# A change to a kernel

A Trainium2 kernel in raw Bass. Each change is traced through the code before it is run; then its result is given, and at the end why.

## The inputs

From the reference program:

~~~python
D_MODEL = 1024
BATCH = 1
SEQ = 256
DEPTH = 2
N_MIXERS = 2
N_HEADS = 16
HEAD_DIM = D_MODEL // N_HEADS
MOBA_BLOCK = 256
MOBA_TOPK = 3
Q_CHUNK = 32
ROPE_THETA = 10000.0
CONV_WIDTH = 3
D_FF = 2816
RMS_EPS = 1e-6
NEG_INF = -1e30
N_CONV_LAYERS = (DEPTH + 1) // 2
N_ATTN_LAYERS = DEPTH // 2
POOL_WINDOWS = (2, 4, 8, 16)
POOL_GROUP = D_MODEL // 8
POOL_WIDTH = POOL_GROUP * len(POOL_WINDOWS)
SSM_D_INNER = D_MODEL
SSM_HEAD_DIM = 64
SSM_HEADS = SSM_D_INNER // SSM_HEAD_DIM
SSM_GROUPS = 2
SSM_STATE = 128
SSM_CONV = 4
SSM_CHUNK = 128
SSM_CONV_DIM = SSM_D_INNER + 2 * SSM_GROUPS * SSM_STATE
EVEN_IN = POOL_WIDTH + SSM_D_INNER + SSM_CONV_DIM + SSM_HEADS
EVEN_MIX = POOL_WIDTH + SSM_D_INNER
FOX_HEADS = 8
FOX_HEAD_DIM = 64
FOX_WIDTH = FOX_HEADS * FOX_HEAD_DIM
MLA_HEADS = 8
MLA_NOPE = 64
MLA_ROPE = 32
MLA_V = 64
MLA_Q_RANK = 512
MLA_KV_RANK = 256
ODD_IN = 3 * FOX_WIDTH + FOX_HEADS + MLA_Q_RANK + MLA_KV_RANK + MLA_ROPE
ATTN_BLOCK = 128
LN_EPS = 1e-5
def setup_inputs(seed=0):
    out = dict(first_inputs(seed))
    for name, value in second_inputs(seed + 1).items():
        if name != "x":
            out[name + "_2"] = value
    return out
def setup_inputs(seed=0):
    import zlib
    import numpy as np
    out = dict(_drawn_inputs(seed))
    spreads = {}
    factors = {'ffn_norm': 3.149,
     'pool_scale_2': 3.271,
     'conv_b_2': 8.0,
     'q_norm_w_2': 8.0,
     'kv_norm_w_2': 8.0,
     'fgate_b_2': 36.136}
    for name, (base, spread) in spreads.items():
        noise = np.random.default_rng([zlib.crc32(name.encode()), seed]).standard_normal(out[name].shape)
        drawn = base * np.exp(spread * noise) if base else spread * noise
        out[name] = __import__('jax').numpy.asarray(drawn.astype(out[name].dtype))
    for name, factor in factors.items():
        out[name] = (out[name] * factor).astype(out[name].dtype)
    return out
~~~

## The kernel

This version passes the check below. Parts that the changes do not touch are left out, as marked.

~~~python
import itertools
from contextlib import ExitStack
import numpy as np
import concourse.bass as bass
from concourse import mybir
F32 = mybir.dt.float32
F32R = mybir.dt.float32r
ACT = mybir.ActivationFunctionType
ALU = mybir.AluOpType
AX_X = mybir.AxisListType.X
D, S, FF = 1024, 256, 2816
CW = 2048
# ... lines 13 to 16 left out
    def f(stage, name, layer, c0, n=256, pad=None):
# ... lines 18 to 37 left out
        for part in range(3):
# ... lines 39 to 65 left out
CHUNKS = {}
for _i, _p in enumerate(PLAN):
    CHUNKS.setdefault(_p[0], []).append(_i)
PER = {stage: PLAN[c[0]][6] for stage, c in CHUNKS.items()}
KTS = {stage: len(c) * PER[stage] for stage, c in CHUNKS.items()}
HEADED = ("ffn0", "ffn1", "ffn2", "ffn3")
LAST = {stage: 3 if stage == "down3" else 2 for stage in PER}
# ... lines 73 to 83 left out
CST = {}
# ... lines 85 to 89 left out
NCST = _n
# ... lines 91 to 113 left out
ALPHA = float((2 * 2) ** 0.25)
# ... lines 115 to 154 left out
def mixed_steps(text, f_stage, b):
    steps, stage = [], None
    for word in text.split():
# ... lines 158 to 161 left out
        elif word == "+":
            steps.append(("pump",))
        elif word in ("+h", "+l"):
            steps.append(({"+h": "pump_hi", "+l": "pump_lo"}[word],))
        elif word == "head":
            steps += head_steps(stage, b - 1)
        elif word == "headturn":
            steps.append(("headturn", stage, 1))
        elif word == "end":
            steps += [s for s in end_steps(stage, b) if s not in steps]
        elif name == "t":
            steps.append(("t", stage) + numbers)
        elif name in ("e", "g"):
            steps.append(("part", stage, 0, "eg".index(name)) + numbers)
        elif name == "f":
            steps.append(("f", f_stage) + numbers)
        else:
            steps.append((name,) + numbers)
    return steps
def end_steps(stage, b):
    kts = range(KTS[stage] - LAST[stage] * PER[stage], KTS[stage])
    out = []
    if 5 <= b < 8:
        for t, j in ((0, 0), (0, 1), (1, 0)):
            out += [("part", stage, t, j, kt) for kt in kts] + [("add", b, t, j)]
            if (t, j) == (0, 1):
                out += [("mean", b, 0), ("centre", b, 0, 0), ("centre", b, 0, 1), ("stats", b, 0)]
# ... lines 189 to 219 stand in the diff
    out += [("pump",), ("pump",)] + [("lsq", 0, 0)] * (h == "cq")
    out += [("t", stage, kt, 1) for kt in range(4)] + [("pump",)]
    if h in HEADED:
        out.append(("headturn", h, 0))
    out += [("t", stage, kt, 1) for kt in range(4, 8)]
    if h in HEADED:
        out.append(("evict", h, 1))
    elif h == "z0":
        out += [("dtin", 1), ("zsilu", 0, 1)]
    return out + [("pump_lo",)]
def ffn_steps(q, b):
# ... lines 231 to 244 left out
    for kt in range(22 - 2 * LAST[f"down{q}"]):
        out += [("t", f"down{q}", kt, 0), ("t", f"down{q}", kt, 1)] + [("pump",)] * (kt % 2)
    return out + end_steps(f"down{q}", b)
def all_steps():
    out = [("warmup", WARM_START), ("turn0", 0, 0), ("turn0", 0, 1), ("full", 0, 0), ("turn0", 1, 0),
           ("turn0", 1, 1), ("full", 1, 0), ("first", 0), ("full", 0, 1), ("full", 1, 1), ("square", 0), ("square", 1),
           ("first", 1), ("turned0", 0, 1), ("turned0", 1, 1), ("whi", 0), ("rest", 0, 0, 1), ("rest", 0, 1, 1), ("wlo", 0),
# ... lines 252 to 261 left out
    for kt in range(4):
# ... lines 263 to 271 left out
    return out
STEPS = all_steps()
def counted(kind):
    return {s: n + 1 for n, s in enumerate(x for x in STEPS if x[0] == kind)}
def releases(s):
    if s[0] == "t":
        _, stage, kt, t = s
        return kt % PER[stage] == PER[stage] - 1 and t == 1 or stage in ("uq", "ukv") and t == 0 and kt == KTS[stage] - 1
    if s[0] == "lo":
        return s[2] == 7
# ... lines 282 to 287 stand in the diff
F_AT = {(s[1], s[2]): n + 1 for n, s in enumerate(
    x for x in STEPS if x[0] == "f" and x[3] == (0 if PLAN[f_chunk(x[1], x[2])][5] == 128 else 1))}
EVEN_RING = [s[0] + ".".join(map(str, s[1:] or (0,))) for s in STEPS if s[0] in (
    "mix", "ends", "btok", "cb", "xtok", "decay", "state", "ysum", "yoff", "yt")]
HEAD_AT = {stage: 2 * n + 2 for n, stage in enumerate(s[1] for s in STEPS if s[0] == "headturn" and s[2])}
ROPE_AT, CROSS_AT, ACROSS_AT = counted("rope"), counted("cross"), counted("across")
VALUED = [s[1] for s in STEPS if s[0] == "p"]
def valued_from(last):
    n = VALUED.index(last)
    return VALUED[n - 1] + 1 if n else 0
def valued_at(head):
    return 1 + sum(last < head for last in VALUED)
def t_end(stage):
    return T_AT["t", stage, KTS[stage] - 1, 1]
END_STAGE = {1: "sc_out", 2: "down0", 3: "moba_out", 4: "down1", 5: "even_out", 6: "down2", 7: "odd_out", 8: "down3"}
class Seq:
    def __init__(self, eng, sem):
        self.eng, self.sem, self.n, self.past = eng, sem, 0, {}
    def wait_ge(self, sem, value):
        if self.past.get(sem.name, 0) < value:
            self.past[sem.name] = value
            self.eng.wait_ge(sem, value)
    def own(self, instruction):
        instruction.then_inc(self.sem, 1)
        self.n += 1
    def settle(self):
        self.wait_ge(self.sem, self.n)
class Area:
    def __init__(self, nc, at, limit, names):
        self.nc, self.at, self.limit, self.names = nc, at, limit, names
    def take(self, shape, dt=F32):
# ... lines 319 to 321 left out
        t = self.nc.alloc_sbuf_tensor_at(f"t{next(self.names)}", shape, dt, offset=self.at)
        self.at += (n + 31) // 32 * 32
        assert self.at <= self.limit, (self.at, self.limit)
# ... lines 325 to 328 left out
def program(nc, ctx, wts, vec, cst, rows, small, pw, x_in, out):
# ... lines 330 to 332 left out
    area_at = lambda at: Area(nc, at, limit, names)
# ... lines 334 to 337 left out
    X = fixed.take([128, 2, D])
    XN = fixed.take([128, 2, D])
    xt_at = fixed.at
    XT = fixed.take([128, 8, 2, S], F32R)
    XTh, XTl = XT[:, :, 0, :], XT[:, :, 1, :]
    grow_at = fixed.at
    grow = fixed.take([128, 1024])
    brow_at = fixed.at
# ... lines 346 to 349 left out
    st = fixed.take([128, 64])
    mhalf = fixed.take([128, 2])
    mix_base = (fixed.at + ALIGN - 1) // ALIGN * ALIGN
    ps = ctx.enter_context(nc.psum_tensor("ps", [128, 8, 512], F32))
# ... lines 354 to 363 left out
    def half_of(j):
        return slice(j * 512, (j + 1) * 512)
    def tok(t):
        return slice(t * 128, (t + 1) * 128)
# ... lines 368 to 371 left out
    cS, cv = (area.take([128, 2, 512]) for _ in range(2))
    rr, diag, ones = area.take([128, S]), area.take([128, 2, 128]), area.take([128, 128])
    cy_at = area.at
    cy, prod = (area.take([128, 2, 512]) for _ in range(2))
# ... lines 376 to 378 left out
    yg, yu, sg = (area.take([128, 2, 512]) for _ in range(3))
# ... lines 380 to 382 left out
    rot_tmp = [rot.take([128, 8, 32]) for _ in range(2)]
# ... lines 384 to 386 left out
    zS = XN
    xb = area.take([128, 12, S])
    Ph = area.take([128, 4, S], F32R)
    us = area_at(area.at).take([128, 4, S + 1])
    Pl = area.take([128, 4, S], F32R)
    area.at += 32
    xtok, xdt = (area.take([128, 2, D]) for _ in range(2))
# ... lines 394 to 437 left out
    s_f, s_t = sem("s_f_chunk_done"), sem("s_t_chunk_done")
# ... lines 439 to 487 left out
        stage, form = PLAN[i][0], PLAN[i][1]
# ... lines 489 to 491 left out
        kt = (c + 1) * PER[stage] - 1
        if stage in ENDED and kt >= KTS[stage] - LAST[stage] * PER[stage]:
# ... lines 494 to 511 left out
    def ffn_read(q, n):
        if n > 1:
            return wide_at(q, n)
        if q < 2:
            return s_cv, 22 * q + n + 1
        return (s_pr if n % 2 else s_silu), 11 * q + n // 2 + 1
# ... lines 518 to 555 left out
    def t_bank(stage, t, j):
        if stage in ("z1", "z2"):
            return 3 * t if stage == "z1" else 1 + t
        return T_BANK[stage] + t if stage in T_BANK else 2 * t + j
# ... lines 560 to 562 left out
        if stage in T_BANK or stage in ("z1", "z2"):
# ... lines 564 to 573 left out
        if stage in ("q0", "k0"):
# ... lines 575 to 595 left out
        kt = (valued_from(16 * a + last) - 16 * a) // 2
# ... lines 597 to 601 left out
        kt = kt if a == 0 else kt % 4
# ... lines 603 to 611 left out
        if stage in ("moba_out", "odd_out"):
# ... lines 613 to 625 left out
        if stage in ("moba_out", "odd_out"):
# ... lines 627 to 629 left out
        if stage in ("uq", "ukv"):
# ... lines 631 to 652 left out
        kind = was.rstrip("0123456789.")
# ... lines 654 to 676 left out
    ATT_MEM = (moba_mem, odd_mem)
# ... lines 678 to 680 left out
    def qk_of(a, h, is_q, cols):
        if a == 0:
            return (qT if is_q else kT)[64 * (h % 2):64 * (h % 2) + 64, h // 2, cols]
        if h < 8:
            return (qh if is_q else kh)[:, h, cols]
        return (qmT if is_q else kmT)[:, h - 8, cols]
    def att_scale(a, h):
        return float(96) ** -0.5 if a == 1 and h >= 8 else 0.125
    def acc(t, j):
        return ps[:, 2 * t + j, :]
# ... lines 691 to 700 left out
    def rows_of(t, j):
        return X[:, t, half_of(j)]
    def pe_program():
        mm, turn = nc.tensor.matmul, nc.tensor.transpose
        def f_block(stage, n, blk):
# ... lines 706 to 709 left out
            o, c = ps[:, bank, blk * S:(blk + 1) * S], slice(blk * 128, (blk + 1) * 128)
# ... lines 711 to 713 left out
            if stage in WIDE:
# ... lines 715 to 717 left out
                cols = [slice(0, 128), slice(128, 256)]
                for m in blocks:
                    for kt in order[:7]:
                        pe.wait_ge(*x_ready(b, kt))
                        mm(ps[:, bank + m, :], H[:, kt, cols[m]], XT[:, kt, :, :].rearrange("p c s -> p (c s)"),
# ... lines 723 to 725 left out
                for m in blocks:
                    for kt in order:
                        mm(ps[:, bank + m, 0:S], L[:, kt, cols[m]], XTh[:, kt, :], start=False, stop=False)
                for m in blocks:
                    ins = mm(ps[:, bank + m, :], H[:, last, cols[m]], XT[:, last, :, :].rearrange("p c s -> p (c s)"),
# ... lines 731 to 734 left out
            for k0 in (0, 4):
                if k0 == 4:
                    pe.wait_ge(s_lo, split_at(i))
                for kt in range(k0, k0 + 4):
                    pe.wait_ge(s_xh, xh_at(b, 1, kt // 4))
                    mm(o, H[:, kt, c], XTh[:, kt, :], start=kt == 0, stop=False)
                    mm(o, L[:, kt, c], XTh[:, kt, :], start=False, stop=False)
                for kt in range(k0, k0 + 4):
                    pe.wait_ge(*x_ready(b, kt))
                    ins = mm(o, H[:, kt, c], XTl[:, kt, :], start=False, stop=kt == 7)
            if blk == width // 128 - 1:
                ins.then_inc(s_f, 1)
        def first_half(quarter):
# ... lines 748 to 750 left out
            for blk in range(2):
                for kt in (2 * quarter, 2 * quarter + 1):
                    ins = mm(ps[:, blk, 0:S], W[:, kt, blk * 128:(blk + 1) * 128], XF[:, kt, :], start=kt == 0, stop=False)
            ins.then_inc(s_rawread, 1)
        def second_half():
            H = wh[:, 0, :].rearrange("p (k n) -> p k n", k=8)
            L = wl[:, 0, :].rearrange("p (k n) -> p k n", k=8)
            for w, x in ((H, XTh), (H, XTl), (L, XTh)):
                pe.wait_ge(*((s_hi, 1) if w is H else (s_lo, 1)))
                pe.wait_ge(*((s_xh, xh_at(0, 1, 1)) if x is XTh else (s_xl, xl_at(0, 1, 1))))
                for blk in range(2):
                    for kt in range(4, 8):
# ... lines 763 to 769 stand in the diff
            H = wh[:, i % NHI, 0:n * per].rearrange("p (k n) -> p k n", k=per)
            L = wl[:, i % NLO, 0:n * per].rearrange("p (k n) -> p k n", k=per)
            hi, lo = t_in(stage, kt, False)[:, tok(t)], t_in(stage, kt, True)[:, tok(t)]
            pe.wait_ge(s_lo, split_at(i))
            one_tile = stage[:4] == "head" or stage in ("q0", "z0", "cq")
            if one_tile:
                pe.wait_ge(s_xh, xh_at(t_norm(stage), t, kt // 4))
            else:
                pe.wait_ge(*t_ready(stage, kt))
            for part in passes:
                a, w = ((hi, H), (hi, L), (lo, H))[part]
                if one_tile and part == 2:
                    pe.wait_ge(s_xl, xl_at(t_norm(stage), t, kt // 4))
                for j in js:
# ... lines 784 to 791 stand in the diff
            bank, src = 4 + 2 * t + j, (X if b >= 4 or b == 0 else XN)[:, t, half_of(j)]
            if b > 0:
                pe.wait_ge(*turn_bank_free(b, bank))
                pe.wait_ge(s_norm, normed_at(b, t, j))
            else:
                pe.wait_ge(s_id, 16)
                pe.wait_ge(s_x[t], 16)
            for i in range(4):
                ins = turn(ps[:, bank, tok(i)], src[:, tok(i)], ident)
            ins.then_inc(s_turn, 1)
        def head_turned(stage, t):
            pe.wait_ge(*head_copied(stage, t))
            for i in range(4):
                if i % 2 == 0:
                    pe.wait_ge(*acc_free(f_ready(stage), 1, i // 2))
                ins = turn(head_bank(t, i), head_rows(t)[:, tok(i)], ident)
            ins.then_inc(s_headt, 1)
        def scores(a, h):
# ... lines 810 to 821 left out
            for t, c0, c1 in ((0, 0, 128), (1, 128, 384)):
                for i in heads:
                    ins = mm(ps[:, 4 + i % 2, c0:c1], qk_of(a, i, True, tok(t)), qk_of(a, i, False, slice(0, c1 - c0)),
# ... lines 825 to 827 left out
        def turn_probs(s, a, h):
# ... lines 829 to 831 left out
            for c in range(3):
                ins = turn(ps[:, 6, tok(c)], Pb[:, h % 4, tok(c)], ident)
            ins.then_inc(s_pt, 1)
        def values(a, last):
            PT, first = ATT_MEM[a][1], valued_from(16 * a + last) - 16 * a
            if first:
                pe.wait_ge(s_ol, valued_at(16 * a + first - 1))
# ... lines 839 to 845 left out
            for n, h in enumerate(range(first, last, 2)):
                for kt, q, p in ((0, slice(0, 256), slice(0, 256)), (1, slice(128, 256), slice(256, 384))):
                    for i in (h, h + 1):
                        ins = mm(ps[64 * (i % 2):64 * (i % 2) + 64, 7, n * S + q.start:n * S + q.stop],
                                 value_of(a, i, kt), PT[:, i % 4, p], start=kt == 0, stop=kt == 1)
            ins.then_inc(s_pv, 1)
        def cross(s, half, is_q, i0):
            pe.wait_ge(*six_free(s))
            pe.wait_ge(s_rope, max(ROPE_AT["rope", half, is_q, t] for t in range(2)))
            for i in range(2):
                for t in range(2):
                    c0 = 512 * (1 - is_q) + (2 * i0 + i) * 128
                    ins = turn(ps[:, 6, i * S + t * 128:i * S + (t + 1) * 128], XN[:, t, c0:c0 + 128], ident)
            ins.then_inc(s_cross, 1)
        def even_step(name, *k):
# ... lines 861 to 863 left out
            if name == "mix":
# ... lines 865 to 867 left out
                mm(ps[:, bank, 0:S], pwt[:, g, :], summed(2 * (g % 2) + (g + 1) % 2), start=True,
                   stop=True).then_inc(s_mix, 1)
            elif name == "ends":
                pe.wait_ge(s_dready, 1)
                mm(ps[:, bank, 0:16], GT, da[:, 0:16], start=True, stop=True)
                mm(ps[:, bank, 16:32], U, da[:, 16:32], start=True, stop=True).then_inc(s_endm, 1)
            elif name == "btok":
                pe.wait_ge(s_xs, 1)
                for g in range(2):
                    ins = turn(ps[:, bank, tok(g)], xb[:, 8 + g, 0:128], ident)
                ins.then_inc(s_btm, 1)
            elif name == "cb":
                pe.wait_ge(s_xs, 2)
                for i in range(4):
                    c, g = i // 2, i % 2
                    ins = mm(ps[:, bank, tok(i)], xb[:, 8 + g, tok(c)], xb[:, 10 + g, tok(c)], start=True, stop=True)
                ins.then_inc(s_cbm, 1)
            elif name == "xtok":
                g, t = k
                pe.wait_ge(s_xs, XBC.index(2 * g + 1) + 1)
                for i in range(4):
                    ins = turn(ps[:, bank, tok(i)], xb[:, 4 * g + i, tok(t)], ident)
                ins.then_inc(s_xtm, 1)
            elif name == "decay":
                n = k[0]
                pe.wait_ge(s_after, 1)
                for part, spread in enumerate((s_spread, s_spread_lo)):
                    pe.wait_ge(spread, n + 1)
                    ins = mm(ps[:, bank, :], GTr[:], uda[:, part].rearrange("p i l -> p (i l)"),
                             start=part == 0, stop=part == 1)
                ins.then_inc(s_decm, 1)
            elif name == "state":
# ... lines 900 to 902 left out
                mm(ps[:, bank, :], Btok[:, tok(g)], xdec[:, half_of(g)], start=True, stop=True).then_inc(s_stm, 1)
            elif name == "ysum":
# ... lines 905 to 908 left out
                for i in range(4):
                    h = 8 * g + 4 * q + i
                    ins = mm(ps[:, bank, i * 64:(i + 1) * 64], ex[:, n % 2, i, :], xdt[:, c, h * 64:(h + 1) * 64],
                             start=True, stop=True)
                ins.then_inc(s_ym, 1)
            elif name == "yoff":
# ... lines 915 to 917 left out
                mm(ps[:, bank, 0:256], xb[:, 10 + g, 128:256], prev[:, h0 * 64:(h0 + 4) * 64], start=True,
                   stop=True).then_inc(s_yom, 1)
            elif name == "yt":
                pe.wait_ge(s_gn, 2)
                for i in range(2):
                    for t in range(2):
                        ins = turn(ps[:, bank, i * S + t * 128:i * S + (t + 1) * 128],
                                   xtok[:, t, tok(2 * k[0] + i)], ident)
                ins.then_inc(s_ytm, 1)
        def latent(k):
# ... lines 928 to 930 left out
            for i in range(2):
                for t in range(2):
                    ins = turn(ps[:, bank, i * S + t * 128:i * S + (t + 1) * 128],
                               cqkv[k // 2][t][:, tok(2 * (k % 2) + i)], ident)
            ins.then_inc(s_latm, 1)
        def forget_sums():
            pe.wait_ge(s_lf, 1)
            pe.wait_ge(s_xl, xl_at(6, 1, 0))
            mm(ps[0:8, 6, 0:S], lf[:, 0:8], UO, start=True, stop=False)
            mm(ps[0:8, 6, 128:S], lf[:, 8:16], U, start=False, stop=True).then_inc(s_fcm, 1)
        def across(s, a, i):
# ... lines 942 to 948 left out
            for h in range(2):
                for t in range(2):
                    src = qm[t] if a == 0 else km[:, t, :]
                    ins = turn(ps[0:96, 6, h * S + t * 128:h * S + (t + 1) * 128],
                               src[:, (2 * i + h) * 96:(2 * i + h + 1) * 96], ident)
            ins.then_inc(s_acm, 1)
        for s in STEPS:
# ... lines 956 to 958 left out
                    second_half()
                else:
                    f_block(*k)
            elif kind == "t":
                t_part(s, *k, js=range(len(t_cols(k[0]))))
            elif kind == "hi":
                t_part(s, *k, js=[0], passes=(0, 1))
            elif kind == "lo":
                t_part(s, *k, js=[0], passes=(2,))
            elif kind == "headturn":
# ... lines 969 to 974 stand in the diff
                turn_rows(0, *k)
            elif kind == "first":
                first_half(*k)
            elif kind == "scale":
                t = k[0]
                pe.wait_ge(s_full, 4)
                pe.wait_ge(s_diag, t + 1)
                turn(ps[:, 7, tok(t)], diag[:, t, :], ident).then_inc(s_rrm, 1)
            elif kind == "warmup":
                pe.wait_ge(s_zeros, 1)
                for _ in range(k[0]):
                    mm(ps[:, 0, 0:256], Mh[:, 0, 0:128], Mh[:, 0, :], start=True, stop=True)
# ... lines 987 to 1002 left out
    def act_program():
        copy, activation = nc.scalar.copy, nc.scalar.activation
        nxt = [NHI]
        def hi(i):
# ... lines 1007 to 1013 left out
        def first_hi():
            sl = slice(CW // 2, CW)
            act.wait_ge(s_raw[0], 16)
            copy(wh[:, 0, sl], wraw[:, 0, sl]).then_inc(s_hi, 1)
        def squared(b, t, j):
            act.wait_ge(s_add, 4 * (b - 1) + 2 * t + j + 1)
            activation(acc(t, j), rows_of(t, j), ACT.Square,
                       accum_out=st[:, 4 * t + j:4 * t + j + 1]).then_inc(s_sq, 1)
        def deviations(b, t):
# ... lines 1023 to 1025 left out
            activation(ps[:, 4 + 2 * t:6 + 2 * t, :], XN[:, t, :].rearrange("p (a n) -> p a n", a=2), ACT.Square,
                       bias=st[:, 16 * t + 14:16 * t + 15], scale=1.0 / 32,
                       accum_out=st[:, 16 * t + 13:16 * t + 14]).then_inc(s_dev, 1)
        def first_tap(dst, src, name, col, done, bias=None):
            for blk in range(2):
                sl = slice(blk * S, (blk + 1) * S)
                if bias is None:
# ... lines 1033 to 1068 left out
        def exps(a, h):
            H, (Pb, _, sc), k = 16 * a + h, ATT_MEM[a], h % 4
# ... lines 1071 to 1091 left out
        def copy_values(stage, v, c0, done):
            act.wait_ge(s_t, t_end(stage))
            for t in range(2):
                copy(v[:, t, c0:c0 + 512], ps[:, t_bank(stage, t, 0), :]).then_inc(done, 1)
# ... lines 1096 to 1104 left out
        def even_step(name, *k):
# ... lines 1106 to 1120 left out
            elif name == "dtsoft":
                e, u, _, _, l = dt_soft
# ... lines 1123 to 1168 left out
            elif name == "zsilu":
                half, t = k
                c0, n = ((0, 496), (496, 264), (760, 264))[half]
                act.wait_ge(s_t, T_AT["lo", "z0", 7, 0] if half == t == 0 else t_end(f"z{half}"))
                if half == 0:
                    act.wait_ge(s_dtadd, t + 1)
                activation(zS[:, t, c0:c0 + n], ps[:, t_bank(f"z{half}", t, 0), 0:n], ACT.Silu).then_inc(s_zs, 1)
            elif name == "gate":
                for t in range(2):
                    act.wait_ge(s_gate, t + 1)
                    activation(xdt[:, t, :], xtok[:, t, :], ACT.Square, accum_out=st[:, t:t + 1]).then_inc(s_gsq, 1)
# ... lines 1180 to 1182 left out
        def odd_step(name, *k):
            if name == "lsq":
                x, t = k
                n, c = (512, 256)[x], 40 + 2 * x + t
                act.wait_ge(s_t, T_AT["lo", "cq", 7, 0] if (x, t) == (0, 0) else t_end(("cq", "ckv")[x]))
                if x:
                    act.wait_ge(s_fin, 2)
                activation(cqkv[x][t], ps[:, 2 - 2 * x + t, 0:n], ACT.Square,
                           accum_out=st[:, c:c + 1]).then_inc(s_lsq, 1)
# ... lines 1192 to 1196 left out
            elif name == "fsoft":
                e, u, _, _, l = f_soft
                softplus(1, e, u, l)
            elif name == "queries":
                t = k[0]
                act.wait_ge(s_latm, 3)
                act.wait_ge(s_t, T_AT["t", "uq", 3, t])
# ... lines 1204 to 1206 left out
            elif name == "kvs":
# ... lines 1208 to 1210 left out
                act.wait_ge(s_t, T_AT["t", "ukv", 1, t])
# ... lines 1212 to 1232 left out
        for s in STEPS:
# ... lines 1234 to 1242 left out
            elif kind == "square":
                t = k[0]
                act.wait_ge(s_x[t], 16)
                for j in range(2):
                    activation((cv if t else cS)[:, j, :], X[:, t, half_of(j)], ACT.Square,
                               accum_out=st[:, 4 * t + j:4 * t + j + 1]).then_inc(s_sq, 1)
            elif kind == "warmup":
                if k[0] == WARM_START:
                    first = slice(CST["ident"], NCST)
                    nc.scalar.dma_start(cs[:, first], cst[:, first]).then_inc(s_id, 16)
# ... lines 1253 to 1256 left out
            elif kind == "add":
# ... lines 1258 to 1261 left out
            elif kind == "diag":
# ... lines 1263 to 1265 left out
                activation(diag[:, t, :], ones[:], ACT.Copy, scale=st[:, 60 + t:61 + t]).then_inc(s_diag, 1)
# ... lines 1267 to 1270 left out
            elif kind == "turn":
# ... lines 1272 to 1274 left out
            elif kind == "evict":
                stage, t = k
                act.wait_ge(s_t, T_AT[("lo", f"head_{stage}", 7, 0) if t == 0 else ("t", f"head_{stage}", 7, 1)])
# ... lines 1278 to 1326 left out
    def dve_program():
        tt, ts, stt = nc.vector.tensor_tensor, nc.vector.tensor_scalar, nc.vector.scalar_tensor_tensor
        nxt = [NLO]
        def lo(i):
# ... lines 1331 to 1337 left out
        def first_lo():
            sl = slice(CW // 2, CW)
            dve.wait_ge(s_hi, 1)
            tt(wl[:, 0, sl], wraw[:, 0, sl], wh[:, 0, sl].bitcast(F32), ALU.subtract).then_inc(s_lo, 1)
        def sc_wide_sum(n, dst):
# ... lines 1343 to 1345 left out
            tt(d, ps[:, bank:bank + 2, 0:S], d, ALU.add).then_inc(s_sc_wide, 1)
        def added(b, t, j):
            xs, c = rows_of(t, j), st[:, 4 * t + j:4 * t + j + 1]
            stage = END_STAGE[b]
            dve.wait_ge(s_t, T_AT["part", stage, t, j, KTS[stage] - 1])
            if b >= 5:
                o = st[:, 16 * t + 6 * j:16 * t + 6 * j + 6]
                rs = XN[:, t, half_of(j)]
                if b < 8:
                    stt(out=rs, in0=xs, scalar=ALPHA, in1=acc(t, j), op0=ALU.mult, op1=ALU.add,
                        accum_out=st[:, 16 * t + j:16 * t + j + 1]).then_inc(s_add, 1)
# ... lines 1357 to 1363 stand in the diff
            else:
                tt(xs, acc(t, j), xs, ALU.add).then_inc(s_add, 1)
# ... lines 1366 to 1371 stand in the diff
                dve.wait_ge(s_sq, 4 * b + 2 * t + 2)
                dve.settle()
                stt(out=c[1], in0=c[1], scalar=1.0 / D, in1=c[0], op0=ALU.mult, op1=ALU.add).then_inc(s_stats, 1)
                return
            if b < 8:
                dve.wait_ge(s_dev, 2 * b + t - 9)
# ... lines 1378 to 1384 stand in the diff
        def mean(b, t):
            c = [st[:, 16 * t + i:16 * t + i + 1] for i in (0, 1, 12, 14)]
            dve.wait_ge(s_add, 4 * (b - 1) + 2 * t + 2)
            ts(c[3], c[0], c[1], -1.0 / (32 * D), ALU.add, ALU.mult).then_inc(s_mean, 1)
            dve.own(ts(c[2], c[0], c[1], 1.0 / D, ALU.add, ALU.mult))
        def normed(b, t, j):
            sl = half_of(j)
            xs, rs = X[:, t, sl], XN[:, t, sl]
            dve.wait_ge(s_row, row_at(b))
            if b < 5:
                dve.wait_ge(s_pow, 2 * b + t + 1)
                stt(out=xs if b == 4 else rs, in0=xs, scalar=st[:, 4 * t + 1:4 * t + 2], in1=grow[:, sl],
                    op0=ALU.mult, op1=ALU.mult).then_inc(s_norm, 1)
                return
            sq = st[:, 16 * t + 13:16 * t + 14]
            dve.settle()
            dve.wait_ge(s_pow, 2 * b + t + 1)
            stt(out=xs, in0=xs, scalar=sq, in1=brow[:, sl], op0=ALU.mult, op1=ALU.add).then_inc(s_norm, 1)
        def centred(b, t, j):
            sl = half_of(j)
            dve.wait_ge(s_row, row_at(b))
            dve.settle()
            dve.own(stt(out=X[:, t, sl], in0=XN[:, t, sl], scalar=st[:, 16 * t + 12:16 * t + 13], in1=grow[:, sl],
                        op0=ALU.subtract, op1=ALU.mult))
        def other_taps(dst, src, name, col, stride, taps, tapped, done):
            for n in range(1, taps):
                for blk in range(2):
# ... lines 1412 to 1415 left out
                    ins = stt(out=o, in0=src[:, blk * S:(blk + 1) * S - n],
                              scalar=vcol(name, col + blk + (taps - 1 - n) * stride), in1=o, op0=ALU.mult, op1=ALU.add)
                    if done and (n, blk) == (taps - 1, 1):
                        ins.then_inc(done, 1)
                    else:
                        dve.own(ins)
        def split(parts, hi_sem, hi_at, done):
            dve.wait_ge(hi_sem, hi_at)
            for src, hi, lo_, scale in parts:
                if scale is None:
                    ins = tt(lo_, src, hi.bitcast(F32), ALU.subtract)
                else:
                    ins = stt(out=lo_, in0=src, scalar=scale, in1=hi.bitcast(F32), op0=ALU.mult, op1=ALU.subtract)
# ... lines 1429 to 1445 left out
        def wide_sum(q, n):
# ... lines 1447 to 1449 left out
            if q < 2:
                u = conv_in(q, n).rearrange("p (a s) -> p a s", a=2)
                dve.wait_ge(s_half_out, 20 * q + n - 1)
                tt(u, ps[:, bank:bank + 2, 0:S], u, ALU.add).then_inc(s_wide, 1)
# ... lines 1454 to 1458 left out
        def maxima(a, h):
            H, (Pb, _, sc), k, bank = 16 * a + h, ATT_MEM[a], h % 4, 4 + h % 2
# ... lines 1461 to 1464 left out
            for sl, masked, col in ((slice(0, 128), MASK[:, 128:256], 0), (slice(128, 384), MASK, 1)):
                ins = nc.vector.tensor_tensor_reduce(
                    out=Pb[:, k, sl], in0=ps[:, bank, sl], in1=masked, scale=-att_scale(a, h), scalar=3.0e38,
                    op0=ALU.add, op1=ALU.min, accum_out=sc[:, k, col:col + 1])
            ins.then_inc(s_nmax, 1)
        def normalise(a, h):
            H, (Pb, _, sc), k = 16 * a + h, ATT_MEM[a], h % 4
            dve.wait_ge(s_exp, H + 1)
            dve.own(nc.vector.reciprocal(sc[:, k, 6:8], sc[:, k, 4:6]))
            dve.settle()
            ts(Pb[:, k, 0:128], Pb[:, k, 0:128], sc[:, k, 6:7], None, ALU.mult)
            ts(Pb[:, k, 128:384], Pb[:, k, 128:384], sc[:, k, 7:8], None, ALU.mult).then_inc(s_pnorm, 1)
        def rope_half(src, dst, heads, half, tab, t, tmp, done):
# ... lines 1478 to 1485 left out
            dve.own(tt(o2, x2, cos, ALU.mult))
            dve.settle()
            tt(o1, o1, t1, ALU.subtract)
            ins = tt(o2, o2, t2, ALU.add)
# ... lines 1490 to 1493 left out
        def softplus(call, x, bufs):
# ... lines 1495 to 1499 left out
            ts(u[:], e[:], 1.0, None, ALU.add).then_inc(s_soft_v, 1)
# ... lines 1501 to 1514 left out
        def rms(t, dst, src, n, col, squared_, stats_, powed, done, at):
            c = st[:, col:col + 1]
            dve.wait_ge(squared_, at)
            ts(c, c, 1.0 / n, RMS_EPS, ALU.mult, ALU.add).then_inc(stats_, 1)
            dve.wait_ge(powed, at)
            ts(dst, src, c, None, ALU.mult).then_inc(done, 1)
        def even_step(name, *k):
# ... lines 1522 to 1529 left out
            elif name == "dtin":
                t = k[0]
                dve.wait_ge(s_t, t_end("z0") if t else T_AT["lo", "z0", 7, 0])
                tt(da[:, 16 * t:16 * t + 16], ps[:, t_bank("z0", t, 0), 496:512], sm[:, 0:16], ALU.add).then_inc(s_dtadd, 1)
# ... lines 1534 to 1582 left out
            elif name == "ysum":
                n = k[0]
                g, c, q = n // 4, n // 2 % 2, n % 2
                sl = slice((8 * g + 4 * q) * 64, (8 * g + 4 * q + 4) * 64)
                dve.wait_ge(s_ym, n + 1)
                dve.wait_ge(s_xd, 2 * g + c + 1)
                tt(xtok[:, c, sl], ps[:, bank, 0:256], xtok[:, c, sl], ALU.add).then_inc(s_ysum, 1)
            elif name == "yoff":
                n = k[0]
                h0, i = 8 * (n // 4) + 4 * (n % 2), YOFF.index(n) + 1
                sl = slice(h0 * 64, (h0 + 4) * 64)
# ... lines 1594 to 1601 left out
                tt(xtok[:, 1, sl], xtok[:, 1, sl], yo[:, i % 2, :], ALU.add).then_inc(s_yadd, 1)
# ... lines 1603 to 1613 left out
        def odd_step(name, *k):
            if name == "lrms":
# ... lines 1616 to 1618 left out
                ts(cqkv[x][t], ps[:, 2 - 2 * x + t, 0:(512, 256)[x]], st[:, c:c + 1], None, ALU.mult).then_inc(s_lrms, 1)
            elif name == "latent":
                h_, l_, wname = ((CQh, CQl, "q_norm_w_2"), (CKh, CKl, "kv_norm_w_2"))[k[0] // 2]
                kts = (2 * (k[0] % 2), 2 * (k[0] % 2) + 1)
                split([(ps[:, (7, 4, 5)[k[0]], i * S:(i + 1) * S], h_[:, kt, :], l_[:, kt, :], vcol(wname, kt))
                       for i, kt in enumerate(kts)], s_lath, k[0] + 1, s_lat)
            elif name == "forget":
                dve.wait_ge(s_t, t_end("ckv"))
                tt(lf[:].rearrange("p (t c) -> p t c", t=2), ps[:, 0:2, 288:296],
                   sm[:, 48:56].unsqueeze(1).to_broadcast([128, 2, 8]), ALU.add).then_inc(s_fin, 1)
                nc.vector.tensor_copy(krt, ps[:, 0:2, 256:288]).then_inc(s_fin, 1)
            elif name == "fsoft":
                dve.wait_ge(s_fin, 1)
                softplus(1, lf[:], f_soft)
                dve.own(ts(lf[:], lf[:], 0.0, None, ALU.min))
                dve.settle()
# ... lines 1635 to 1639 left out
            elif name == "queries":
# ... lines 1641 to 1643 left out
                dve.settle()
# ... lines 1645 to 1649 left out
            elif name == "krope":
# ... lines 1651 to 1653 left out
                for t in range(2):
                    rope_half(krt[:, t:t + 1, :], kr2[:, t:t + 1, :], 1, 16, ROPE2, t, odd_tmp, None)
                    dve.settle()
# ... lines 1657 to 1661 left out
        for s in STEPS:
            kind, k = s[0], s[1:]
            if kind in ("pump", "pump_lo"):
                lo(nxt[0])
                nxt[0] += 1
            elif kind == "wlo":
                if k[0] == 0:
                    first_lo()
                else:
                    lo(k[0])
            elif kind == "square":
                t = k[0]
                c = [st[:, 4 * t + i:4 * t + i + 1] for i in range(2)]
                dve.wait_ge(s_sq, 2 * t + 2)
                dve.own(ts(c[0], c[0], 1.0 / D, RMS_EPS, ALU.mult, ALU.add))
                dve.settle()
                stt(out=c[1], in0=c[1], scalar=1.0 / D, in1=c[0], op0=ALU.mult, op1=ALU.add).then_inc(s_stats, 1)
            elif kind == "vectors":
                dve.wait_ge(s_vec, 16)
            elif kind == "mask":
                dve.wait_ge(s_in, 32)
            elif kind == "add":
# ... lines 1684 to 1689 stand in the diff
                normed(*k)
            elif kind == "centre":
                centred(*k)
            elif kind == "rest":
                b, t, j = k
                dve.wait_ge(s_xh, xh_at(b, t, j))
                x = XF[:, 4 * j:4 * j + 4, tok(t)] if b == 0 else turned(t, j)
                tt(xt_of(XTl, t, j), x, xt_of(XTh, t, j).bitcast(F32), ALU.subtract).then_inc(s_xl, 1)
            elif kind == "scale":
                if k[0] == 1:
                    dve.wait_ge(s_rrm, 2)
                    dve.own(nc.vector.tensor_copy(rr[:], ps[:, 7, 0:S]))
                    dve.settle()
# ... lines 1703 to 1730 left out
            elif kind == "sc_b":
                m = k[0]
                sc_wide_sum(3 * m + 2, prod)
                dve.settle()
# ... lines 1735 to 1746 left out
            elif kind == "rope":
                half, is_q, t = k
                dve.wait_ge(s_t, t_end(("k", "q")[is_q] + str(half)))
# ... lines 1750 to 1753 left out
                c0 = 512 * (1 - is_q)
                rope_half(ps[:, t_bank(("k", "q")[is_q] + str(half), t, 0), :].rearrange("p (h d) -> p h d", d=64),
                          XN[:, t, c0:c0 + 512].rearrange("p (h d) -> p h d", d=64), 8, 32, ROPE, t, rot_tmp, s_rope)
# ... lines 1757 to 1769 left out
    def pool_program():
        tt, copy, memset = nc.gpsimd.tensor_tensor, nc.gpsimd.tensor_copy, nc.gpsimd.memset
# ... lines 1772 to 1778 left out
        def pool_sums(g):
            at = 2 * (g % 2)
# ... lines 1781 to 1785 left out
            pool.own(tt(summed(at), us[:, g, 1:S + 1], us[:, g, 0:S], ALU.add))
            for i in range(1, g + 1):
                pool.settle()
                pool.own(tt(summed(at + i % 2), summed(at + (i + 1) % 2), summed(at + (i + 1) % 2, 1 << i), ALU.add))
            cnt = cs[:, CST["cnt"] + 16 * g:CST["cnt"] + 16 * g + 16]
            src, dst = (summed(at + (g + n) % 2) for n in range(2))
            pool.settle()
            pool.own(tt(dst[:, 0:16], src[:, 0:16], cnt, ALU.mult))
            pool.settle()
# ... lines 1795 to 1802 left out
        for s in STEPS:
            kind, k = s[0], s[1:]
            if kind == "rows":
# ... lines 1806 to 1813 left out
                elif b == 7:
                    pool.wait_ge(s_t, T_AT["t", "odd_out", 3, 1])
                load_rows(b)
            elif kind == "square":
                pool.wait_ge(s_stats, k[0] + 1)
                pool.wait_ge(s_half, 1)
                tt(st[:, 60 + k[0]:61 + k[0]], st[:, 4 * k[0] + 1:4 * k[0] + 2], mhalf[:, 0:1], ALU.pow).then_inc(s_pow, 1)
# ... lines 1821 to 1856 left out
    def sp_program():
# ... lines 1858 to 1869 left out
        dma(X[:, 0, :], x_in[0, tok(0), :]).then_inc(s_x[0], 16)
        dma(X[:, 1, :], x_in[0, tok(1), :]).then_inc(s_x[1], 16)
        for c0, c1, done in ((0, 512, s_first[0]), (512, 1024, s_first[1]), (1024, CW, s_raw[0])):
            dma(wraw[:, 0, c0:c1], wts[0, :, c0:c1]).then_inc(done, 16)
# ... lines 1874 to 1879 left out
        for s in STEPS:
# ... lines 1881 to 1896 left out
            elif kind == "norm" and k[0] == 8:
                _, t, j = k
                sp.wait_ge(s_norm, normed_at(8, t, j))
                dma(out[0, tok(t), half_of(j)], X[:, t, half_of(j)]).then_inc(s_out, 16)
# ... lines 1901 to 1906 left out
def layout(i):
    wts = np.zeros((len(PLAN), 128, CW), np.float32)
    for n, (_, _, name, layer, cols, width, nk, k0) in enumerate(PLAN):
        names = name if isinstance(name, tuple) else (name,)
        dst = wts[n, :, 0:width * nk].reshape(128, nk, width)
        at = 0
        for part, (c0, m) in enumerate(cols):
# ... lines 1914 to 1941 left out
~~~

## The check

Each version is built for the chip and then run in the instruction-level simulator with its race detector on. The run must end, and the outputs must be finite and agree with the reference within bounds. A version can fail by a data race, a semaphore race, a deadlock, NaN or inf, wrong values, a read of memory that it has not written, or a refusal by the build. The simulator fills memory that was never written with NaN and refuses most reads of bytes that still belong to an earlier tile.

## Change 1, to the kernel above

~~~diff
--- before.py
+++ after.py
@@ -189,31 +189,31 @@
         out += [("norm", b, 0, 0), ("norm", b, 0, 1)]
         for n, kt in enumerate(kts):
             out.append(("part", stage, 1, 1, kt))
-            if n in (2, 3):
-                out.append(("turn", b, 0, n - 2))
+            if n == 3:
+                out += [("turn", b, 0, 0), ("turn", b, 0, 1)]
         return out + [("add", b, 1, 1), ("mean", b, 1), ("centre", b, 1, 0), ("centre", b, 1, 1), ("stats", b, 1),
                       ("rest", b, 0, 0), ("rest", b, 0, 1), ("norm", b, 1, 0), ("norm", b, 1, 1)]
     for t, j in ((0, 0), (0, 1), (1, 0)):
         out += [("part", stage, t, j, kt) for kt in kts] + [("add", b, t, j)]
         if (t, j) == (0, 1):
             out += [("stats", b, 0)] + normed_steps(b, 0, 0) + normed_steps(b, 0, 1)
+    if b == 8:
+        for piece in range(2):
+            out += [("piece", stage, kt, piece) for kt in kts] + [("add_piece", piece)]
+        return out + [("stats", 8, 1)] + [(kind, 8, 1, j) for kind in ("centre", "norm") for j in range(2)]
     for n, kt in enumerate(kts):
         out.append(("part", stage, 1, 1, kt))
-        if b < 8 and n in (1, 2):
-            out.append(("turn", b, 0, n - 1))
+        if b < 8 and n == 2:
+            out += [("turn", b, 0, 0), ("turn", b, 0, 1)]
     out.append(("add", b, 1, 1))
-    if b == 8:
-        return out + [("stats", b, 1)] + [(kind, b, 1, j) for kind in ("centre", "norm") for j in range(2)]
     return out + [("rest", b, 0, 0), ("stats", b, 1), ("rest", b, 0, 1), ("norm", b, 1, 0), ("norm", b, 1, 1)]
 def normed_steps(b, t, j):
     return [("centre", b, t, j)] * (b >= 5) + [("norm", b, t, j)]
 def head_steps(h, b):
     stage = f"head_{h}" if h in HEADED else h
     lo = [("lo", stage, kt, 0) for kt in range(8)]
-    n = 4 if b >= 5 else 0
-    out = [("hi", stage, kt, 0) for kt in range(8)] + lo[:n] + [("turn", b, 1, 0)]
-    n, m = n, (8 if b >= 5 else 2)
-    out += lo[n:m] + [("turn", b, 1, 1)] + lo[m:]
+    n = 6 if b >= 5 else 2
+    out = [("hi", stage, kt, 0) for kt in range(8)] + lo[:n] + [("turn", b, 1, 0), ("turn", b, 1, 1)] + lo[n:]
     if h in HEADED:
         out.append(("evict", h, 0))
     out += [("rest", b, 1, 0), ("rest", b, 1, 1)] + [("dtin", 0), ("zsilu", 0, 0)] * (h == "z0")
@@ -282,6 +282,9 @@
     if s[0] == "part":
         _, stage, t, j, kt = s
         return kt == KTS[stage] - 1 or ((t, j) == (1, 1) and kt % PER[stage] == PER[stage] - 1)
+    if s[0] == "piece":
+        _, stage, kt, piece = s
+        return kt == KTS[stage] - 1
     return False
 T_AT = {s: n + 1 for n, s in enumerate(x for x in STEPS if releases(x))}
 ENDED = {s[1] for s in STEPS if s[0] == "part"}
@@ -763,7 +766,7 @@
                         ins = mm(ps[:, blk, 0:S], w[:, kt, blk * 128:(blk + 1) * 128], x[:, kt, :], start=False,
                                  stop=w is L and kt == 7)
             ins.then_inc(s_f, 1)
-        def t_part(step, stage, kt, t, js, passes=(0, 1, 2)):
+        def t_part(step, stage, kt, t, js, passes=(0, 1, 2), piece=None):
             per = PER[stage]
             i, k, cols = CHUNKS[stage][kt // per], kt % per, t_cols(stage)
             n = PLAN[i][5]
@@ -784,8 +787,16 @@
                     if kt == 0 and part == 0:
                         pe.wait_ge(*t_bank_free(stage, t, j))
                     c0, c1 = cols[j]
-                    ins = mm(ps[:, t_bank(stage, t, j), 0:c1 - c0], a, w[:, k, c0:c1],
-                             start=kt == 0 and part == 0, stop=kt == KTS[stage] - 1 and part == 2)
+                    at = 0
+                    if piece is not None:
+                        at = 256 * piece
+                        c0, c1 = c0 + at, c0 + at + 256
+                    first, bank = kt == 0, t_bank(stage, t, j)
+                    if piece == 1:
+                        at, bank, first = 0, 4, kt == KTS[stage] - LAST[stage] * per
+                        pe.wait_ge(*ffn_read(3, 20))
+                    ins = mm(ps[:, bank, at:at + c1 - c0], a, w[:, k, c0:c1],
+                             start=first and part == 0, stop=kt == KTS[stage] - 1 and part == 2)
             if releases(step):
                 ins.then_inc(s_t, 1)
         def turn_rows(b, t, j):
@@ -969,6 +980,8 @@
                 head_turned(*k)
             elif kind == "part":
                 t_part(s, k[0], k[3], k[1], [k[2]])
+            elif kind == "piece":
+                t_part(s, k[0], k[1], 1, [1], piece=k[2])
             elif kind == "turn":
                 turn_rows(*k)
             elif kind == "turn0":
@@ -1357,7 +1370,11 @@
                     return
                 stt(out=rs, in0=xs, scalar=ALPHA, in1=acc(t, j), op0=ALU.mult, op1=ALU.add).then_inc(s_add, 1)
                 dve.wait_ge(s_add, 4 * (b - 1) + 2 * t + j + 1)
-                dve.own(nc.vector.bn_stats(out=o, in_=rs))
+                if t == 0:
+                    dve.own(nc.vector.bn_stats(out=o, in_=rs))
+                else:
+                    for i in range(2):
+                        dve.own(nc.vector.bn_stats(out=st[:, 32 + 6 * i:38 + 6 * i], in_=rs[:, 256 * i:256 * i + 256]))
                 return
             if b == 1:
                 stt(out=xs, in0=acc(t, j), scalar=st[:, 60 + t:61 + t], in1=xs, op0=ALU.mult, op1=ALU.add).then_inc(s_add, 1)
@@ -1366,6 +1383,15 @@
             if j == 0:
                 dve.wait_ge(s_sq, 4 * b + 2 * t + 1)
                 dve.own(ts(c, c, 1.0 / D, RMS_EPS, ALU.mult, ALU.add))
+        def added_piece(i):
+            dve.wait_ge(s_t, T_AT["piece", "down3", KTS["down3"] - 1, i])
+            cols = slice(512, 1024) if i == 0 else slice(768, 1024)
+            if i == 0:
+                dve.own(stt(out=XN[:, 1, cols], in0=X[:, 1, cols], scalar=ALPHA, in1=acc(1, 1), op0=ALU.mult, op1=ALU.add))
+            else:
+                dve.own(tt(XN[:, 1, cols], XN[:, 1, cols], ps[:, 4, 0:256], ALU.add))
+            dve.settle()
+            dve.own(nc.vector.bn_stats(out=st[:, 44 + 6 * i:50 + 6 * i], in_=XN[:, 1, 512 + 256 * i:768 + 256 * i]))
         def stats(b, t):
             if b < 5:
                 c = [st[:, 4 * t + i:4 * t + i + 1] for i in range(2)]
@@ -1378,7 +1404,7 @@
                 ts(st[:, 16 * t + 13:16 * t + 14], st[:, 16 * t + 13:16 * t + 14], LN_EPS, None, ALU.add).then_inc(s_stats, 1)
                 return
             dve.settle()
-            dve.own(nc.vector.bn_aggr(out=st[:, 16 * t + 12:16 * t + 14], in_=st[:, 16 * t:16 * t + 12]))
+            dve.own(nc.vector.bn_aggr(out=st[:, 16 * t + 12:16 * t + 14], in_=st[:, 32:56] if t else st[:, 0:12]))
             dve.settle()
             sq = st[:, 16 * t + 13:16 * t + 14]
             ts(sq, sq, LN_EPS, None, ALU.add).then_inc(s_stats, 1)
@@ -1684,6 +1710,8 @@
                 added(*k)
             elif kind == "mean":
                 mean(*k)
+            elif kind == "add_piece":
+                added_piece(*k)
             elif kind == "stats":
                 stats(*k)
             elif kind == "norm":
~~~

### Trace

1. The hunks in order.
- `end_steps`, b 5..7: both `turn` steps of tile 0 move to `n == 3`. For b 1..4 both move to `n == 2`. For b = 8 the parts (1,1) become `piece` steps with `add_piece`.
- `head_steps`: both turns of tile 1 come after `lo[:n]`, n = 6 or 2. Banks 6 and 7, `s_turn`, `s_norm`.
- `releases`: `piece` steps count on `s_t`, which alters `T_AT`.
- `t_part`: piece 0 writes `ps[:, 3, 0:256]`, piece 1 writes `ps[:, 4, 0:256]` after `ffn_read(3, 20)`.
- PE dispatch of `piece`.
- `added`: at b = 8, t = 1, two `bn_stats` into `st[:, 32:44]`.
- `added_piece`: `XN[:, 1, 512:1024]`, `acc(1, 1)`, bank 4, `st[:, 44:56]`, no `s_add`.
- `stats`: `bn_aggr` over `st[:, 32:56]` for t = 1.
- DVE dispatch of `add_piece`.

2. Do the moved turns disturb any count? The order of turns stays (b,0,0), (b,0,1), (b,1,0), (b,1,1), so `s_turn` values hold. Each keeps `pe.wait_ge(*turn_bank_free(b, bank))` and `pe.wait_ge(s_norm, normed_at(b, t, j))`. For b < 5 both go later or stay: (b,0,0) from n = 1 to 2, (b,1,0) from 0 to 2 `lo` steps. For b >= 5, (b,0,0) goes from n = 2 to 3, (b,1,0) from 4 to 6 `lo` steps, (b,1,1) earlier, from 8 to 6. The earlier one needs `("norm", b, 1, 1)`, the last step of `end_steps`, which precedes the head steps and waits on `s_pow` and `s_row`, not on `lo` matmuls. The `rest` steps still follow their turns in `STEPS`. `down2` has 22 kts, LAST 2, PER 2 (from `22 - 2 * LAST`), so kts 18..21 and n reaches 3; the old code also used n = 3. The body of `turn_bank_free` is left out. No cycle in the printed lines.

3. Steps for b = 8. `LAST["down3"]` = 3, so kts = 16..21, chunks 8, 9, 10 of the stage. The main loop runs `t` steps for kt 0..15 with both j, so bank `2 * 1 + 1` = 3 holds the partial sum over kt 0..15 for all 512 columns, started at kt 0 with `start` true.
- Piece 0, kt 16: `at` = 0, weight columns `c0..c0+256` of `cols[1]`, `first` = False, bank 3. It adds onto `ps[:, 3, 0:256]`. At kt 21, part 2, `stop` is set and `s_t` rises.
- Piece 1, kt 16: `c0 + 256..c0 + 512`, then `at` = 0, bank 4, `first` = (16 == 22 - 6) true, `start` at part 0 only. Kts 17..21 accumulate.
Does any `start` clear bits under an open group? The Trainium skill, PSUM — Partial Sum Buffer, states that `first_mm` clears bits only in the bank holding the output. Bank 4's start leaves bank 3 alone, and banks 0..2 hold other groups.

4. The sums. `added_piece(0)` writes `XN[:, 1, 512:1024] = ALPHA * X + acc(1, 1)`: columns 512..767 complete, columns 768..1023 with kt 0..15 only. `added_piece(1)` adds `ps[:, 4, 0:256]`, the kt 16..21 part of exactly those columns. Every kt is counted once. Bank 3 columns 256..511 were written by the `t` steps, so the whole read is of written data. Each instruction has one PSUM input.

5. Bank conflicts.
- Bank 3: the VectorE read follows `dve.wait_ge(s_t, T_AT["piece", "down3", 21, 0])`. The Trainium skill, TensorE: Matmul & The Clock Gate, states that matmuls end in program order, so that increment covers all writes to bank 3. Piece 1 writes bank 4, so PE does not touch bank 3 during the read.
- Bank 4 read: follows the wait for `("piece", "down3", 21, 1)`.
- Bank 4 write: who read it last? `ffn_read(3, 20)` has n > 1 and returns `wide_at(3, 20)`. The mapping of n to banks is left out, so n = 20 cannot be matched to bank 4 from the text. A printed chain helps: piece 1 follows the `t` steps and parts up to kt 21, each behind `pe.wait_ge(*t_ready(stage, kt))`, whose input derives from the last gate and up results.
- `deviations` writes banks 4..7 only for b < 8 (`s_dev` is waited under `if b < 8`), and b = 8 has no turns, so bank 4 has no new writer.

6. `s_t` counts. Old (1,1) parts released at kts 17, 19, 21; the pieces release at kt 21 twice. `T_AT` is rebuilt from `releases`, and PE increments under the same predicate, so values agree. Removed keys: `("part", "down3", 1, 1, 17/19/21)`. `added` no longer runs for (8,1,1), since that `add` step is gone. The function at `if stage in ENDED and kt >= KTS[stage] - LAST[stage] * PER[stage]` may look such keys up for slot reuse; its body and callers are left out. `down3` holds the last chunks, and pumps occur only in the kt 0..15 loop, so no chunk follows chunks 8..10 in the printed steps. `ENDED` still contains `down3` through the other three parts.

7. `s_add`. The increment to 32 is gone. Printed waits: `added` waits 29, 30, 31 at b = 8; `mean` and `squared` use `4 * (b - 1) + 2 * t + ...` and `mean` is listed only for b 5..7. No printed wait needs 32. ScalarE's `add` branch is left out, but its step is removed with it.

8. VectorE ordering, hand run for t = 1.
- `added(8,1,0)`: `stt` increments `s_add` to 31, wait 31, two `bn_stats` on `XN[:, 1, 0:256]` and `256:512`.
- `added_piece(0)`: `stt` owned, `settle`, `bn_stats` on 512..767 into `st[:, 44:50]`.
- `added_piece(1)`: `tt` reads and writes 768..1023, written by the first `stt`, already covered by the `settle`. The outstanding `bn_stats` reads 512..767, disjoint. Then `settle`, `bn_stats` into `st[:, 50:56]`.
- `stats(8,1)`: `settle`, `bn_aggr` into `st[:, 28:30]`, `settle`. `centred` settles before reading `XN` and column 28.
The write to `XN[:, 1, 512:1024]` against earlier readers sits where the old `stt` sat, behind a wait at the same point in the PE stream.

9. The new `st` columns 32..55, inside `[128, 64]`. Four groups of 6, all written before `bn_aggr`, each over 256 elements, equal counts. The Trainium skill does not say what width `bn_aggr` accepts; 24 columns is a whole number of 6-column records. Earlier users: `lsq` writes `c = 40 + 2 * x + t`, 40..43, on ScalarE, and `lrms` reads them on VectorE. Those results feed `uq`/`ukv`, attention, `odd_out` and `down3`, and the `bn_stats` follows an `s_t` wait on `down3`, so the semaphore chain orders them. Other users of 32..55 in omitted lines are not visible. Tile 0 keeps `st[:, 0:12]` and 12..13.

10. Weighing. No printed line gives a certain fault. Possible ones, by order met: a missing `T_AT` key or a `bn_aggr` width refused at build, then a race on bank 4 or `st`. The riskiest new access is the piece 1 write to bank 4, closed by `pe.wait_ge(*ffn_read(3, 20))` with the preceding `t_ready` waits. The forecast is a pass.

Verdict before the run: it passes the check (chance of passing: 77 in 100).

### Result

The version passed the check. It also gave the right result on a Trainium2 chip.

## Why change 1 passed

A near version failed with a data race:

~~~text
PsumBankConflict: PSUM bank conflict (core 0): DVE READ(ps) and the earlier PE WRITE(ps) both use PSUM bank 3, partitions 0-31, and nothing orders them: the earlier instruction is PE instruction #6431 and engine DVE is only synchronized with PE instructions through #6425.
Prior Instruction I-7388 :  PE Matmult out=[dt.float32@ps_set+1792:[[4096, 128], [1, 256]]] in=[dt.float32r@t1_50_set+7936:[[10240, 128], [1, 256]], dt.float32r@t24_73_set+4480:[[5632, 128], [1, 128]]] start_tensor_calc=False stop_tensor_calc=False tile_size=(128, 128) tile_position=(0, 0) 
[cut]
~~~

From that version to this one:

~~~diff
--- before.py
+++ after.py
@@ -792,6 +792,10 @@
                         at = 256 * piece
                         c0, c1 = c0 + at, c0 + at + 256
-                    ins = mm(ps[:, t_bank(stage, t, j), at:at + c1 - c0], a, w[:, k, c0:c1],
-                             start=kt == 0 and part == 0, stop=kt == KTS[stage] - 1 and part == 2 and piece != 0)
+                    first, bank = kt == 0, t_bank(stage, t, j)
+                    if piece == 1:
+                        at, bank, first = 0, 4, kt == KTS[stage] - LAST[stage] * per
+                        pe.wait_ge(*ffn_read(3, 20))
+                    ins = mm(ps[:, bank, at:at + c1 - c0], a, w[:, k, c0:c1],
+                             start=first and part == 0, stop=kt == KTS[stage] - 1 and part == 2)
             if releases(step):
                 ins.then_inc(s_t, 1)
@@ -1381,10 +1385,12 @@
                 dve.own(ts(c, c, 1.0 / D, RMS_EPS, ALU.mult, ALU.add))
         def added_piece(i):
-            cols = slice(512 + 256 * i, 768 + 256 * i)
             dve.wait_ge(s_t, T_AT["piece", "down3", KTS["down3"] - 1, i])
-            dve.own(stt(out=XN[:, 1, cols], in0=X[:, 1, cols], scalar=ALPHA, in1=ps[:, 3, 256 * i:256 * i + 256],
-                        op0=ALU.mult, op1=ALU.add))
+            cols = slice(512, 1024) if i == 0 else slice(768, 1024)
+            if i == 0:
+                dve.own(stt(out=XN[:, 1, cols], in0=X[:, 1, cols], scalar=ALPHA, in1=acc(1, 1), op0=ALU.mult, op1=ALU.add))
+            else:
+                dve.own(tt(XN[:, 1, cols], XN[:, 1, cols], ps[:, 4, 0:256], ALU.add))
             dve.settle()
-            dve.own(nc.vector.bn_stats(out=st[:, 44 + 6 * i:50 + 6 * i], in_=XN[:, 1, cols]))
+            dve.own(nc.vector.bn_stats(out=st[:, 44 + 6 * i:50 + 6 * i], in_=XN[:, 1, 512 + 256 * i:768 + 256 * i]))
         def stats(b, t):
             if b < 5:
~~~

The easiest place to break was the split of the last `down3` part into two pieces. VectorE reads piece 0 while TensorE is already writing piece 1. In the near version both pieces went to `t_bank(stage, t, j)`, bank `2 * 1 + 1` = 3. The message shows it: the write starts at `ps_set+1792`, and 3 × 512 + 256 = 1792, which is piece 1's columns in bank 3. The VectorE read is `ps[:, 3, 0:256]` in `added_piece(0)`, since `added_piece(1)` waits for the last matmul of piece 1. Its wait on `T_AT["piece", "down3", KTS["down3"] - 1, i]` covers TensorE through #6425 only, and the write is #6431.

The columns are disjoint, but the Trainium skill, PSUM — Partial Sum Buffer, states that two engines on one bank and quadrant collide even at different addresses. The message applies the same rule.

The line `at, bank, first = 0, 4, kt == KTS[stage] - LAST[stage] * per` keeps this version right. Piece 1 becomes its own group in bank 4, started at kt 16, so TensorE leaves bank 3 alone after piece 0's `s_t` increment. `added_piece(0)` takes all of `acc(1, 1)`, including the kt 0..15 sums of columns 768..1023. `added_piece(1)` adds `ps[:, 4, 0:256]` after its own wait. `pe.wait_ge(*ffn_read(3, 20))` likely guards bank 4 against its earlier reader; no run that writes bank 4 without it is shown.

The trace in hindsight. The forecast was right. Step 5 decided it: "Piece 1 writes bank 4, so PE does not touch bank 3 during the read", the conflict the near version hit. Steps 3 and 4 confirmed the sums: kts 16..21 in bank 4, each kt counted once. Steps 2, 5, 6, 7 and 9 rested on left-out lines: `turn_bank_free`, the banks behind `wide_at(3, 20)`, the `T_AT` lookup for `ENDED` stages, ScalarE's `add` branch and other users of `st[:, 32:56]`. The pass settles these for the checker: no key was missing, the 24-column `bn_aggr` built, and no race was reported on bank 4 or `st`.

To carry over. When a matmul result is split by columns so that VectorE can read one piece while TensorE writes the next, check that the pieces lie in different PSUM banks or quadrants, since disjoint columns of one bank still collide. A piece moved to a new bank in which no other group is open can begin with its own `start`, as here; it needs a wait that covers the other engines' last accesses to that bank, writes as well as reads, unless an earlier wait already does, and an add of any partial sum left in the old bank.
